# A change to a kernel

A Trainium2 kernel in raw Bass. Each change is traced through the code before it is run; then its result is given, and at the end why.

## The inputs

From the reference program:

~~~python
D_MODEL = 1024
BATCH = 1
SEQ = 256
DEPTH = 2
MLA_HEADS = 8
QK_NOPE_DIM = 64
QK_ROPE_DIM = 32
QK_HEAD_DIM = QK_NOPE_DIM + QK_ROPE_DIM
V_HEAD_DIM = 64
Q_LORA_RANK = 384
KV_LORA_RANK = 256
ROPE_THETA = 10000.0
Q_BLOCK = 128
RWKV_HEAD_DIM = 64
RWKV_HEADS = 4
RWKV_WIDTH = RWKV_HEADS * RWKV_HEAD_DIM
DECAY_LORA = 64
AAA_LORA = 64
GATE_LORA = 128
MV_LORA = 32
GN_EPS = 64e-5
CONV_WIDTH = 256
CONV_K = 3
D_FF = 4 * D_MODEL
N_BRANCH = 3
NORM_EPS = 1e-6
GATE_COLS = N_BRANCH * D_MODEL
MLA_COLS = Q_LORA_RANK + KV_LORA_RANK + QK_ROPE_DIM
RWKV_COLS = 3 * RWKV_WIDTH + DECAY_LORA + AAA_LORA + GATE_LORA
CONV_COLS = 3 * CONV_WIDTH
IN_COLS = GATE_COLS + MLA_COLS + RWKV_COLS + CONV_COLS
DEPTH_2 = 4
N_MIXERS = 4
N_CONV_LAYERS = (DEPTH_2 + 3) // 4
N_HGRN_LAYERS = (DEPTH_2 + 2) // 4
N_MLSTM_LAYERS = (DEPTH_2 + 1) // 4
N_SB_LAYERS = DEPTH_2 // 4
D_FF_2 = 2816
FFN_CONV = 3
CONV_WIDTH_2 = 31
HGRN_EXPAND = 128
HGRN_HEADS = D_MODEL // HGRN_EXPAND
def setup_inputs(seed=0):
    out = dict(first_inputs(seed))
    for name, value in second_inputs(seed + 1).items():
        if name != "x":
            out[name + "_2"] = value
    return out
def setup_inputs(seed=0):
    import zlib
    import numpy as np
    out = dict(_drawn_inputs(seed))
    spreads = {}
    factors = {'mla_q_a_norm': 8.0,
     'mla_kv_a_norm': 4.709,
     'mla_q_norm': 7.91,
     'mla_k_norm': 8.0,
     'rwkv_w2': 4.899,
     'rwkv_a0': 3.551,
     'rwkv_k_k': 3.542,
     'rwkv_k_a': 2.685,
     'rwkv_ln_w': 3.17,
     'rwkv_ln_b': 7.543,
     'rwkv_v_mu': 3.002,
     'rwkv_v0': 6.682,
     'ffn_conv_b_2': 6.168,
     'cc_b_pw1_2': 8.0,
     'cc_dw_b_2': 8.0,
     'cc_ln_g_2': 8.0,
     'cc_ln_b_2': 25.398,
     'cc_b_pw2_2': 8.0,
     'hg_lb_logits_2': 8.0,
     'hg_norm_g_2': 8.0,
     'ml_conv_b_2': 8.0,
     'ml_w_gates_2': 7.732,
     'ml_norm_g_2': 7.789,
     'ml_skip_2': 8.0}
    for name, (base, spread) in spreads.items():
        noise = np.random.default_rng([zlib.crc32(name.encode()), seed]).standard_normal(out[name].shape)
        drawn = base * np.exp(spread * noise) if base else spread * noise
        out[name] = jnp.asarray(drawn.astype(out[name].dtype))
    for name, factor in factors.items():
        out[name] = (out[name] * factor).astype(out[name].dtype)
    return out
~~~

## The kernel

This version passes the check below. Parts that the changes do not touch are left out, as marked.

~~~python
from contextlib import ExitStack, contextmanager
import numpy as np
import concourse.bass as bass
from concourse import mybir
F32 = mybir.dt.float32
I32 = mybir.dt.int32
F32R = mybir.dt.float32r
ALU = mybir.AluOpType
ACT = mybir.ActivationFunctionType
AX = mybir.AxisListType
P = 128
T = 256
NT = T // P
D = 1024
KD = D // P
L1 = 2
H_MLA, D_NOPE, D_ROPE, D_V = 8, 64, 32, 64
D_QK = D_NOPE + D_ROPE
# ... lines 19 to 29 left out
GN_EPS = 64e-5
RMS_EPS = 1e-6
LN_EPS = 1e-5
ROPE_THETA = 10000.0
L2 = 4
# ... lines 35 to 43 left out
RING = 6
# ... lines 45 to 49 left out
ARENA = 28672
ARENA_CUTS = (8192, 16384, 26624)
BANK = 512
MAGIC = 12582912.0
TWO_PI = 2.0 * np.pi
PI2_HI = 6.28125
PI2_MID = float(np.float32(round((TWO_PI - PI2_HI) * 2**21) / 2**21))
PI2_LO = float(np.float32(TWO_PI - PI2_HI - PI2_MID))
PI = float(np.nextafter(np.float32(np.pi), np.float32(0)))
BIG = 3.0e38
NEG = -1.0e30
H0, OA, OB, OC, WORK = (n * KD * T for n in range(5))
H0_LOW = ARENA - KD * T
V_FIRST = H0_LOW - N_PAIRS * T
class Block:
    def __init__(self, array, lead, rows, cols, diagonal=False, pad=0, k=0):
        self.pad, self.low = pad, 0
        self.array, self.lead, self.rows, self.cols, self.diagonal = array, lead, rows, cols, diagonal
# ... lines 68 to 77 left out
        self.width, self.side, self.ends_unit, self.number, self.quarter = UNIT, True, True, number, quarter
# ... lines 79 to 85 left out
        for quarter in reversed(range(4)):
# ... lines 87 to 219 left out
    def add(self, name, array, index, n, rows=P):
# ... lines 221 to 223 left out
def parameter_columns():
# ... lines 225 to 253 left out
    c.add("lb", "hg_lb_logits_2", (), L2 * KD)
# ... lines 255 to 258 left out
    c.add("ml_skip", "ml_skip_2", (0,), K_ML)
    c.add("b_if", "ml_b_gates_2", (0,), 2, H_ML)
    c.parts.append(("ml_w_gates_2", (0,), 3 * K_ML, None, c.n))
    c.at["w_if"] = (c.n, 3 * K_ML * 2 * H_ML)
# ... lines 263 to 274 stand in the diff
        "incl": np.concatenate([p <= f, np.ones((P, P)), p <= f], 1),
        "strict": np.concatenate([p < f, np.ones((P, P)), p < f], 1),
# ... lines 277 to 286 stand in the diff
        parts["level", n] = (p // (2 * w) == f // (2 * w)) & (p % (2 * w) < w) & (f % (2 * w) >= w)
    half = D_ROPE // 2
    for k in range(half):
        parts["freq"][[D_NOPE + k, D_NOPE + half + k, D_QK + half + k], 0] = np.float32(ROPE_THETA ** (-(k * 2.0 / D_ROPE)))
        parts["freq"][D_QK + k, 0] = -parts["freq"][D_NOPE + k, 0]
# ... lines 292 to 299 left out
    return at, np.concatenate([np.asarray(a, np.float32) for a in parts.values()], 1)
class Chip:
    def __init__(self, nc, ctx, stream, groups, columns, constants, n_units):
        self.nc, self.stream, self.groups, self.columns, self.constants = nc, stream, groups, columns, constants
        self.n_units = n_units
        def sb(name, n, dt=F32):
            return ctx.enter_context(nc.sbuf_tensor(name, [P, n], dt))
# ... lines 307 to 316 left out
        self.upper = sb_rounded_too("upper", CHUNKS * CHUNK)
        self.x = sb("x", KD * T)
        self.cols = sb("cols", columns.n)
        self.const = sb("const", sum(n for _, n in constants.values()))
        self.ada = sb("ada", L2 * 6 * KD)
        self.ada_sum = sb("ada_sum", PIECE)
        self.small = sb("small", 176)
        self.stat = sb("stat", 8 * T)
        self.cos, self.pos = sb("cos", T), sb("pos", T, I32)
        self.arena = sb_rounded_too("arena", ARENA, ARENA_CUTS)
        self.silu_c = self.small[:, 144:152]
        self.lb, self.lb_rest = self.small[:, 48:56], self.small[:, 56:64]
# ... lines 329 to 331 left out
        self.loaded = [ctx.enter_context(nc.semaphore(f"unit_loaded_{i}")) for i in range(RING)]
        self.weights = Weights(self, ctx)
    def col(self, name, k=0, n=1, rows=P):
        at, count = self.columns.at[name]
        assert k + n <= count
        return self.cols[0:rows, at + k:at + k + n]
    def con(self, name, rows=P, cols=None):
        at, n = self.constants[name]
        return self.const[0:rows, at:at + (cols or n)]
    def bank(self, i, n=BANK, rows=P, at=0):
        return self.psum[0:rows, i * BANK + at:i * BANK + at + n]
# ... lines 343 to 351 left out
    def rounded(self, ap):
        pitch, parts = self.rounded_tensors[ap.tensor.name]
        row, col = divmod(ap.offset, pitch)
# ... lines 355 to 359 left out
    def whole(self, ap):
        return self.rounded(ap).bitcast(F32)
    def split(self, upper, lower):
        return self.rounded(upper), self.rounded(lower)
    def load_unit(self, sp, u):
        slot = u % RING
        sp.dma_start(self.ring[:, slot * UNIT:(slot + 1) * UNIT], self.stream[u]).then_inc(self.loaded[slot], 16)
# ... lines 367 to 369 left out
    def wait_loaded(self, eng, unit):
        eng.wait_ge(self.loaded[unit % RING], 16 * (unit // RING + 1))
class Weights:
    def __init__(self, chip, ctx):
        self.chip = chip
        self.chunks, self.splits = cut_chunks(chip.groups)
        signal = lambda name: ctx.enter_context(chip.nc.semaphore(name))
        self.upper_ready, self.lower_ready, self.used = signal("upper_ready"), signal("lower_ready"), signal("chunks_used")
        self.pieces_taken, self.ada_ready, self.ada_taken = signal("pieces_taken"), signal("ada_ready"), signal("ada_taken")
        self.uppers = self.lowers = self.finished = 0
# ... lines 380 to 395 left out
    def refill(self, sp, blocks):
        chip, per = self.chip, UNIT // PIECE
        ended = [(b.unit, self.pieces_taken, (b.number * 4 + b.quarter + 1) * per) if b.side
                 else (b.unit, self.used, b.chunk.index + 1) for b in blocks if b.ends_unit]
        for unit, signal, count in sorted(ended, key=lambda e: e[0]):
            if unit + RING < chip.n_units:
                sp.wait_ge(signal, count)
                chip.load_unit(sp, unit + RING)
    def place(self, c):
        at, to = (c.unit % RING) * UNIT + c.at, (c.order % CHUNKS) * CHUNK
        return self.chip.ring[:, at:at + c.width], self.chip.upper[:, to:to + c.width]
    def parts(self, b):
        at = (b.chunk.order % CHUNKS) * CHUNK + b.at - b.chunk.at
        return self.chip.split(self.chip.upper[0:b.height, at:at + b.width], self.chip.weight(b))
    def due(self, done, reached):
        if done == len(self.splits):
            return False
        units = [self.splits[done].unit] + [side.unit for side, _, _ in self.pieces.get(done, ())]
# ... lines 414 to 421 stand in the diff
                act.wait_ge(self.used, self.splits[self.uppers - CHUNKS].index + 1)
# ... lines 423 to 430 stand in the diff
            dve.tensor_tensor(self.chip.rounded(raw), raw, self.chip.whole(upper),
                              ALU.subtract).then_inc(self.lower_ready, 1)
            self.lowers += 1
# ... lines 434 to 436 left out
        chip = self.chip
        for side, j, (k, _, place) in self.pieces.get(order, ()):
# ... lines 439 to 453 left out
        chip = self.chip
# ... lines 455 to 461 left out
    def finish(self, dve, number):
        chip = self.chip
# ... lines 464 to 469 left out
        got, bias = chip.bank(self.bank_of[number], KD), chip.col(("ada_b", lead), which * KD, KD)
# ... lines 471 to 485 left out
class Stage:
    def __init__(self, block, semaphores):
        self.block, self.free = block, list(semaphores)
    def signals(self, *names):
        return [self.free.pop(0) for _ in names]
@contextmanager
def fused(chip):
    used, other = chip.semaphores.sets[chip.semaphores.turn], chip.semaphores.sets[1 - chip.semaphores.turn]
    chip.semaphores.turn = 1 - chip.semaphores.turn
    with chip.nc.Block(no_gpsimd_drain=True) as block:
        @block.gpsimd
        def _(pool):
            pool.sem_clear(range(other[0].num, other[-1].num + 1))
        yield Stage(block, used)
@contextmanager
def stage(chip, *names):
    with fused(chip) as st:
        yield (st.block, *st.signals(*names))
class Chain:
    def __init__(self, eng, done):
        self.eng, self.done, self.counts = eng, done, {}
    def __call__(self, ins, done=None):
        done = done or self.done
        self.counts[done.num] = self.counts.get(done.num, 0) + 1
# ... lines 510 to 512 left out
    for _ in dims:
        ap = ap.unsqueeze(len(ap.shape))
    return ap.broadcast_to(list(ap.shape[:len(ap.shape) - len(dims)]) + list(dims))
def over(ap, n):
    ap = ap.unsqueeze(1)
    return ap.broadcast_to([ap.shape[0], n] + list(ap.shape[2:]))
def project(chip, st, name, nk, epilogue, x=None, rhs=None, per=1, x_ready=None, entry=None, after=None, free=None,
            inserts=None):
    w, block = chip.weights, st.block
# ... lines 522 to 526 left out
    act_done, dve_done, dve_chain = st.signals("act_done", "dve_done", "dve_chain")
# ... lines 528 to 534 left out
    def _(sp):
        w.refill(sp, chip.groups[name])
# ... lines 537 to 585 left out
        def _(act):
            for i in range(steps):
                act_step(act, i)
    if "dve" not in given:
        @block.vector
        def _(dve):
            for i in range(steps):
                dve_step(dve, i)
            ending(dve)
    return s
def split_tiles(st, src, x, n, rows_ready=None):
    upper_ready, lower_ready = st.signals("x_upper_ready", "x_lower_ready")
    @st.block.scalar
    def _(act):
        for k in range(n):
            act.activation(x[0][:, k, :], src[:, k, :], ACT.Identity).then_inc(upper_ready, 1)
    @st.block.vector
    def _(dve):
        for k in range(n):
            dve.wait_ge(upper_ready, k + 1)
            dve.tensor_tensor(x[1][:, k, :], src[:, k, :], x[0][:, k, :].bitcast(F32),
                              ALU.subtract).then_inc(lower_ready, 1)
# ... lines 608 to 611 left out
        def _(act):
            for i in range(steps):
                s["act_step"](act, i)
                act.wait_ge(s["ready"], s["through"](i))
                d = dst(i)
                lo = d.base_partition()
                act.activation(d, banks(i)[0][lo:lo + d.shape[0]], ACT.Identity).then_inc(s["free"], 1)
        return "act"
    return epilogue
def project_tokens(chip, name, src, nk, dst, x=None):
# ... lines 622 to 626 left out
        def _(sp):
            w.refill(sp, blocks)
# ... lines 629 to 651 left out
        def _(act):
            for n in range(n_groups):
                end = blocks[(n + 1) * nk - 1].chunk.index
                if x:
                    w.act(act, end - 1)
                act.wait_ge(w.used, end + 1)
                act.activation(dst(0, n), chip.bank(n * NT, blocks[n * nk].width), ACT.Identity)
        @block.vector
        def _(dve):
            for n in range(n_groups):
                end = blocks[(n + 1) * nk - 1].chunk.index
                if x:
                    w.dve(dve, end - 1)
                dve.wait_ge(w.used, end + 1)
                dve.tensor_copy(dst(1, n), chip.bank(n * NT + 1, blocks[n * nk].width))
def norm(chip, src, dst, scratch, groups, n, rows, eps, gain, bias=None, center=False, after=None, func=None):
    size = float(n * rows)
    count = groups * n
    rstd = chip.stat[0:rows, 0:groups * T]
# ... lines 671 to 734 left out
    for _ in range(n):
# ... lines 736 to 739 left out
    act.activation(rstd, var, ACT.Ln, bias=chip.con(("eps", eps))).then_inc(root_ready, 1)
    act.wait_ge(root_ready, 1)
    act.activation(rstd, rstd, ACT.Exp, scale=-0.5).then_inc(root_ready, 1)
def add_and_norm(chip, st, name, nk, x, gain, h, x_ready=None, entry=None):
    w, block = chip.weights, st.block
    xs = chip.x[:, :].rearrange("p (c t) -> p c t", t=T)
    squares = chip.place(OA, KD, T)
    total, rstd = chip.stat[:, 2 * T:3 * T], chip.stat[:, 3 * T:4 * T]
    squared, summed, whole_ready, upper_ready, lower_ready, var_ready, root_ready = st.signals(
        "squared", "summed", "whole_ready", "x_upper_ready", "x_lower_ready", "var_ready", "root_ready")
    upper, lower = h
    def sums(pe):
        ones = chip.con("ones")
        pe.wait_ge(summed, KD - 3)
        pe.matmul(chip.bank(2, T), ones, total, start=True, stop=False)
# ... lines 755 to 759 left out
    def epilogue(block, s, banks, steps):
        @block.scalar
        def _(act):
            def square(i):
                act.wait_ge(s["free"], i + 1)
                act.activation(squares[:, i, :], xs[:, i, :], ACT.Square, scale=1.0 / 32).then_inc(squared, 1)
# ... lines 766 to 773 left out
            if gain:
                act.wait_ge(var_ready, 1)
                root_of(chip, act, rstd, chip.bank(2, T), RMS_EPS, root_ready)
            for k in range(KD if gain else 0):
                act.wait_ge(whole_ready, k + 1)
                act.activation(chip.rounded(upper[:, k, :]), lower[:, k, :], ACT.Identity).then_inc(upper_ready, 1)
        @block.vector
        def _(dve):
            chain = Chain(dve, s["dve_chain"])
            def add_squares(i):
                dve.wait_ge(squared, i + 1)
# ... lines 785 to 798 left out
            dve.wait_ge(root_ready, 2)
            def lower_of(k):
                dve.wait_ge(upper_ready, k + 1)
                dve.tensor_tensor(chip.rounded(lower[:, k, :]), lower[:, k, :], chip.whole(upper[:, k, :]),
                                  ALU.subtract).then_inc(lower_ready, 1)
            for k in range(KD):
                dve.scalar_tensor_tensor(lower[:, k, :], xs[:, k, :], gain(k), rstd, ALU.mult,
                                         ALU.mult).then_inc(whole_ready, 1)
                if k:
                    lower_of(k - 1)
            lower_of(KD - 1)
# ... lines 810 to 848 stand in the diff
def latents(chip):
    return chip.place(WORK, 3, T), chip.place(WORK + 768, 2, T)
def mla_places(chip):
    upper = chip.place(WORK + 1536, 5, T)
    k = chip.place(WORK + 4864, H_MLA, T)
# ... lines 854 to 860 stand in the diff
    squares = chip.place(WORK + 6912, 5, T)
    rstd = chip.stat[:, 2 * T:4 * T]
    table = chip.place(WORK + 16384, T)
    pe_rows, both_rows = slice(D_NOPE, D_QK), slice(D_NOPE, P)
    table_ready, var_ready, turned_ready, root_ready, whole_ready, upper_ready, lower_ready = st.signals(
        "table_ready", "var_ready", "turned_ready", "root_ready", "whole_ready", "latent_upper_ready",
        "latent_lower_ready")
    whole = lambda j: cq[:, j, :] if j < 3 else ckv[:, j - 3, :]
    gain = lambda j: chip.col(("q_a", l), j) if j < 3 else chip.col(("kv_a", l), j - 3)
    def norms(block, s, banks, steps):
        @block.scalar
# ... lines 872 to 877 stand in the diff
                if i < 5:
                    size = R_Q if i < 3 else R_KV
                    act.activation(whole(i), banks(i)[0], ACT.Identity)
                    act.activation(squares[:, i, :], banks(i)[0], ACT.Square, scale=size ** -0.5).then_inc(s["free"], 1)
                else:
                    act.activation(pe_square[pe_rows], banks(i)[0][pe_rows], ACT.Square,
                                   scale=D_QK ** -0.5).then_inc(s["act_done"], 1)
            act.wait_ge(var_ready, 1)
            act.activation(rstd, chip.bank(0), ACT.Ln, bias=chip.con(("eps", RMS_EPS))).then_inc(root_ready, 1)
            act.wait_ge(root_ready, 1)
            act.activation(rstd, rstd, ACT.Exp, scale=-0.5).then_inc(root_ready, 1)
            for j in range(5):
                act.wait_ge(whole_ready, j + 1)
                act.activation(chip.rounded(upper[:, j, :]), whole(j), ACT.Identity).then_inc(upper_ready, 1)
            act.wait_ge(turned_ready, 1)
            for n in range(2):
                heads = slice(n * H_MLA // 2, (n + 1) * H_MLA // 2)
                act.activation(key[both_rows, heads, :], over(chip.bank(1, T)[both_rows], H_MLA // 2), ACT.Identity)
            w.act(act, s["last"])
        @block.vector
# ... lines 898 to 903 stand in the diff
            dve.wait_ge(s["act_done"], 1)
            dve.wait_ge(table_ready, 1)
            dve.tensor_tensor(pe_turned[both_rows], banks(5)[0][both_rows], table[both_rows],
                              ALU.mult).then_inc(s["free"], 1)
            s["ending"](dve)
            def lower_of(j):
                dve.wait_ge(upper_ready, j + 1)
                dve.tensor_tensor(chip.rounded(whole(j)), whole(j), chip.whole(upper[:, j, :]),
                                  ALU.subtract).then_inc(lower_ready, 1)
            dve.wait_ge(root_ready, 2)
# ... lines 914 to 921 left out
    w = chip.weights
    free, = st.signals("banks_free")
    def sums(pe):
        ones = chip.con("ones")
        pe.wait_ge(free, 5)
        for j in range(5):
# ... lines 928 to 977 stand in the diff
    upper, k, pe_square, _ = mla_places(chip)
    q = chip.place(WORK + 2816, H_MLA, T)
    q_squares = chip.place(WORK + 6912, H_MLA, T, rows=D_QK)
    k_squares = chip.place(WORK + 8960, H_MLA, T, rows=D_NOPE)
    v = chip.place(WORK + 11264, NT, H_MLA * D_V)
    rstd = chip.place(WORK + 15360, H_MLA, T)
    table = chip.place(WORK + 14336, T)
# ... lines 985 to 990 left out
    factor, top, shift, total = (chip.small[:, at:at + 16] for at in (0, 16, 32, 80))
    square_scale = D_QK ** -0.5
    with fused(chip) as st:
# ... lines 994 to 997 left out
        def _(pool):
            pool.tensor_scalar(table, chip.cos[:, :], chip.col(("q_norm", l)), None, ALU.mult).then_inc(table_ready, 1)
        def queries(block, s, banks, steps):
            @block.scalar
            def _(act):
                for i in range(steps):
                    s["act_step"](act, i)
                    act.wait_ge(s["ready"], s["through"](i))
                    act.activation(q_squares[:, i, :], banks(i)[0][0:D_QK], ACT.Square,
                                   scale=square_scale).then_inc(s["act_done"], 1)
            @block.vector
            def _(dve):
                for i in range(steps):
# ... lines 1011 to 1014 left out
                    dve.tensor_tensor(q[:, i, :], banks(i)[0], table, ALU.mult).then_inc(s["free"], 1)
# ... lines 1016 to 1020 left out
            def _(act):
                for i in range(steps):
                    s["act_step"](act, i)
                    act.wait_ge(s["ready"], s["through"](i))
                    act.activation(k_squares[:, i, :], banks(i)[0][0:D_NOPE], ACT.Square,
                                   scale=square_scale).then_inc(s["act_done"], 1)
            @block.vector
            def _(dve):
                for i in range(steps):
                    s["dve_step"](dve, i)
                    dve.wait_ge(s["act_done"], i + 1)
                    dve.tensor_scalar(k[0:D_NOPE, i, :], banks(i)[0][0:D_NOPE], chip.col(("k_norm", l))[0:D_NOPE], None,
                                      ALU.mult).then_inc(s["free"], 1)
                s["ending"](dve)
# ... lines 1035 to 1042 left out
        def _(sp):
            w.refill(sp, blocks)
# ... lines 1045 to 1108 left out
        stat = lambda ap, g: ap[:, of_group(g)]
# ... lines 1110 to 1158 left out
            def lower_of(g):
                dve.wait_ge(upper_ready, g + 1)
                dve.tensor_tensor(chip.rounded(o[:, g, :]), out(g), chip.whole(o_upper[:, g, :]),
                                  ALU.subtract).then_inc(lower_ready, 1)
# ... lines 1163 to 1225 left out
    col = lambda name, p: chip.col((name, l), p)
# ... lines 1227 to 1252 left out
        def _(dve):
            if l:
                dve.tensor_scalar(rest_v, chip.col(("v_mu", l), rows=R_MV), -1.0, 1.0, ALU.mult, ALU.add)
            dve.tensor_scalar(rest, chip.col(("mu", l), 0, 8), -1.0, 1.0, ALU.mult, ALU.add).then_inc(rest_ready, 1)
# ... lines 1257 to 1294 left out
        def _(sp):
            for name, _, _ in loras:
                w.refill(sp, chip.groups[name, l])
# ... lines 1298 to 1469 left out
        def _(pool):
            for n, (dst, mask) in enumerate(((ak, "strict"), (rb, "incl"), (rk, "incl"))):
                pool.wait_ge(copied, n + 1)
                pool.tensor_tensor(dst, dst, over(chip.con(mask, cols=P), N), ALU.mult).then_inc(masked, 1)
# ... lines 1474 to 1515 left out
        y_ready, mean_ready, centred, squared, var_ready, root_ready, whole_ready, upper_ready, lower_ready = st.signals(
            "y_ready", "mean_ready", "centred", "squared", "var_ready", "root_ready", "whole_ready", "y_upper_ready",
            "y_lower_ready")
# ... lines 1519 to 1578 left out
        rstd = sw
# ... lines 1580 to 1668 left out
def merge_branches(chip, l):
# ... lines 1670 to 1673 left out
    with fused(chip) as st:
        whole_ready, upper_ready, lower_ready = st.signals("whole_ready", "merged_upper_ready", "merged_ready")
        def gates(block, s, banks, steps):
# ... lines 1677 to 1694 left out
            def _(dve):
                chain = Chain(dve, s["dve_chain"])
                def lower_of(i):
                    dve.wait_ge(upper_ready, i + 1)
                    dve.tensor_tensor(chip.rounded(merged[:, i, :]), merged[:, i, :],
                                      chip.whole(merged_upper[:, i, :]), ALU.subtract).then_inc(lower_ready, 1)
# ... lines 1701 to 1717 left out
        x_ready = add_and_norm(chip, st, ("w_out", l), KD, chip.split(merged_upper, merged),
                               lambda k: chip.col(("mlp_norm", l), k), out, x_ready=lower_ready, entry=entry)
        relu = [chip.stat[:, b * T:(b + 1) * T] for b in range(2)]
        relu_ready, whole_ready, upper_ready, inner_ready = st.signals("relu_ready", "whole_ready", "inner_upper_ready",
                                                                       "inner_ready")
        def squared_relu(block, s, banks, steps):
# ... lines 1724 to 1739 left out
            def _(dve):
                def lower_of(i):
                    dve.wait_ge(upper_ready, i + 1)
                    dve.tensor_tensor(chip.rounded(inner[:, i, :]), inner[:, i, :], chip.whole(inner_upper[:, i, :]),
                                      ALU.subtract).then_inc(inner_ready, 1)
# ... lines 1745 to 1750 left out
                lower_of(steps - 1)
                s["ending"](dve)
            return "act dve"
        went_up = project(chip, st, ("up", l), KD, squared_relu, x=chip.split(*out), x_ready=x_ready)
        def entry(pe, step):
            pe.wait_ge(went_up["free"], F1 // P - 3 + step)
        gain = (lambda k: chip.col(("attn_norm", l + 1), k)) if l + 1 < L1 else None
        x_ready = add_and_norm(chip, st, ("down", l), F1 // P, chip.split(inner_upper, inner), gain, out,
# ... lines 1759 to 1800 stand in the diff
def modulated(chip):
    return slot2(chip, 0), slot2(chip, 13)
def modulate(chip, i, j):
    x = chip.x[:, :].rearrange("p (c t) -> p c t", t=T)
    upper, lower = modulated(chip)
    with stage(chip, "whole_ready", "upper_ready") as (block, whole_ready, upper_ready):
        @block.vector
        def _(dve):
            for k in range(KD):
                dve.tensor_scalar(lower[:, k, :], x[:, k, :], ada_col(chip, i, 3 * j + 1, k),
                                  ada_col(chip, i, 3 * j, k), ALU.mult, ALU.add).then_inc(whole_ready, 1)
            for k in range(KD):
                dve.wait_ge(upper_ready, k + 1)
                dve.tensor_tensor(chip.rounded(lower[:, k, :]), lower[:, k, :], chip.whole(upper[:, k, :]), ALU.subtract)
        @block.scalar
        def _(act):
            for k in range(KD):
                act.wait_ge(whole_ready, k + 1)
                act.activation(chip.rounded(upper[:, k, :]), lower[:, k, :], ACT.Identity).then_inc(upper_ready, 1)
def add_and_center(chip, st, i, j, name, nk, x, x_ready=None, entry=None, bias=None):
    w, block = chip.weights, st.block
    xs = chip.x[:, :].rearrange("p (c t) -> p c t", t=T)
    squares = slot2(chip, 1)
    upper, lower = modulated(chip)
    scaled = [chip.stat[:, b * T:(b + 1) * T] for b in range(2)]
    total, rstd = chip.stat[:, 2 * T:3 * T], chip.stat[:, 3 * T:4 * T]
    gain, shift = chip.col(("post_g", i, j), 0, KD), chip.col(("post_b", i, j), 0, KD)
# ... lines 1828 to 1831 left out
    free, summed, mean_ready, centred, squared, var_ready, root_ready, normed, upper_ready, lower_ready = st.signals(
        "banks_free", "summed", "mean_ready", "centred", "squared", "var_ready", "root_ready", "normed", "x_upper_ready",
        "x_lower_ready")
    def statistics(pe):
        ones = chip.con("ones")
        pe.wait_ge(summed, KD - 2)
        pe.matmul(chip.bank(1, T), ones, total, start=True, stop=False)
        keep_busy(chip, pe, 1)
        pe.wait_ge(free, KD)
        pe.matmul(chip.bank(1, T), ones, xs[:, KD - 1, :], start=False, stop=True).then_inc(mean_ready, 1)
        keep_busy(chip, pe, 2)
        for k in range(KD):
            pe.wait_ge(squared, k + 1)
# ... lines 1845 to 1848 left out
    def epilogue(block, s, banks, steps):
        @block.scalar
        def _(act):
# ... lines 1852 to 1861 left out
            for k in range(KD if not last else 0):
                act.wait_ge(normed, k + 1)
                act.activation(chip.rounded(upper[:, k, :]), xs[:, k, :], ACT.Identity, scale=h_gain[:, k:k + 1],
                               bias=h_bias[:, k:k + 1]).then_inc(upper_ready, 1)
# ... lines 1866 to 1907 left out
            def lower_of(k):
                dve.wait_ge(upper_ready, k + 1)
                dve.tensor_tensor(chip.rounded(lower[:, k, :]), lower[:, k, :], chip.whole(upper[:, k, :]),
                                  ALU.subtract).then_inc(lower_ready, 1)
# ... lines 1912 to 1919 left out
    project(chip, st, name, nk, epilogue, x=x, x_ready=x_ready, entry=entry, after=statistics, free=free)
# ... lines 1921 to 1928 left out
    started, gate_ready, whole_ready, upper_ready, inner_ready = st.signals(
        "conv_started", "gate_ready", "whole_ready", "inner_upper_ready", "inner_ready")
# ... lines 1931 to 1975 left out
            def lower_of(m):
                dve.wait_ge(upper_ready, m + 1)
                dve.tensor_tensor(chip.rounded(inner[:, m, :]), inner[:, m, :], chip.whole(inner_upper[:, m, :]),
                                  ALU.subtract).then_inc(inner_ready, 1)
# ... lines 1980 to 2001 left out
    on_pool, on_dve, on_pe = range(0, 1), range(1, 6), range(6, KD)
# ... lines 2003 to 2092 left out
    norm(chip, conv, conv, slot2(chip, 12), 1, KD, P, LN_EPS, gain=lambda k: chip.col("cc_g", k),
         bias=lambda k: chip.col("cc_b", k), center=True, func=ACT.Silu)
# ... lines 2095 to 2101 left out
    w, block = chip.weights, st.block
# ... lines 2103 to 2110 left out
    restart_ready, forgets_ready, logs_ready, v_ready, exponents_ready, exps_ready, multiplied = st.signals(
        "restart_ready", "forgets_ready", "logs_ready", "v_ready", "exponents_ready", "exps_ready", "multiplied")
    @block.gpsimd
    def _(pool):
        pool.memset(t2, 1.0).then_inc(restart_ready, 1)
        pool.wait_ge(restart_ready, 1)
        pool.memset(chunks(t2)[:, :, 0:1], 0.0).then_inc(restart_ready, 1)
# ... lines 2118 to 2147 left out
    def _(sp):
        w.refill(sp, blocks)
# ... lines 2150 to 2175 left out
    def _(dve):
        for n in range(2):
            w.dve(dve, ends[n] - 1)
            dve.wait_ge(w.used, ends[n] + 1)
            dve.tensor_copy(v[:, 1, n * BANK:(n + 1) * BANK], chip.bank(v_bank(n, 1))).then_inc(v_ready, 1)
        w.dve(dve, ends[1])
    def queries(block, s, banks, steps):
        @block.scalar
        def _(act):
            for c in range(steps):
                s["act_step"](act, c)
                act.wait_ge(s["ready"], s["through"](c))
                act.activation(q[:, c, :], banks(c)[0], ACT.Silu).then_inc(s["free"], 1)
# ... lines 2189 to 2262 left out
    squares, rstd = slot2(chip, 9), slot2(chip, 10)
# ... lines 2264 to 2389 left out
            def lower_of(n):
                dve.wait_ge(upper_ready, n + 1)
                dve.tensor_tensor(chip.rounded(o[:, pairs[n], :]), o[:, pairs[n], :], chip.whole(o_upper[:, pairs[n], :]),
                                  ALU.subtract)
# ... lines 2394 to 2447 left out
        used, before = chip.weights.used, blocks[0].chunk.index
        @block.sync
        def _(sp):
            chip.weights.refill(sp, blocks)
# ... lines 2452 to 2465 left out
        def _(act):
            for m in range(K_ML):
                act.wait_ge(used, before + m + 1)
                act.activation(vf[:, m, :], chip.bank(m % 4, T), ACT.Identity).then_inc(features_taken, 1)
        @block.vector
        def _(dve):
            for m in range(K_ML):
                dve.wait_ge(used, before + m + 1)
                dve.tensor_copy(v[:, :, m * P:(m + 1) * P],
                                chip.bank(4 + m % 4, T).rearrange("p (a b) -> p a b", b=P)).then_inc(tokens_taken, 1)
# ... lines 2476 to 2609 left out
    norm(chip, hc, hc, k, H_ML, per_head, P, LN_EPS, gain=lambda n: chip.col("ml_norm", n), center=True,
         after=lambda chain, m: chain.eng.scalar_tensor_tensor(hc[:, m, :], xc[:, m, :], chip.col("ml_skip", m),
                                                               hc[:, m, :], ALU.mult, ALU.add))
# ... lines 2613 to 2615 left out
        whole_ready, upper_ready, lower_ready = st.signals("whole_ready", "x_upper_ready", "x_lower_ready")
# ... lines 2617 to 2634 left out
                def lower_of(m):
                    dve.wait_ge(upper_ready, m + 1)
                    dve.tensor_tensor(chip.rounded(hc[:, m, :]), hc[:, m, :], chip.whole(hc_upper[:, m, :]),
                                      ALU.subtract).then_inc(lower_ready, 1)
# ... lines 2639 to 2769 left out
def second_network(chip):
    modulate(chip, 0, 0)
    for i, mixer in enumerate(MIXERS):
        out = mixer(chip, i)
        with fused(chip) as st:
            name, nk, x, x_ready, entry = out(st)
            x_ready = add_and_center(chip, st, i, 0, name, nk, x, x_ready=x_ready, entry=entry)
            x_ready = conv_ffn(chip, st, i, x_ready)
            if i + 1 < L2:
                MIXER_INPUTS[i + 1](chip, st, i + 1, x_ready)
# ... lines 2780 to 2787 stand in the diff
        with stage(chip) as (block,):
            @block.sync
            def _(sp):
                sp.dma_start(out, chip.x[:, :]).then_inc(chip.out_written, 16)
                sp.wait_ge(chip.out_written, 16)
def features_first(a, rows=P):
    return a.reshape(-1, rows).T
def kernel(**inputs):
# ... lines 2796 to 2798 left out
    n_units = place_weights(groups)
# ... lines 2800 to 2817 left out
    cols = np.zeros((P, columns.n), np.float32)
# ... lines 2819 to 2827 left out
    constants, const = shape_constants()
    x = np.asarray(inputs["x"])
    x = np.ascontiguousarray(x[0].reshape(T, KD, P).transpose(2, 1, 0)).reshape(P, KD * T)
    positions = np.ascontiguousarray(inputs["positions"])
# ... lines 2832 to 2841 left out
~~~

## The check

Each version is built for the chip and then run in the instruction-level simulator with its race detector on. The run must end, and the outputs must be finite and agree with the reference within bounds. A version can fail by a data race, a semaphore race, a deadlock, NaN or inf, wrong values, a read of memory that it has not written, or a refusal by the build. The simulator fills memory that was never written with NaN and refuses most reads of bytes that still belong to an earlier tile.

## Change 1, to the kernel above

~~~diff
--- before.py
+++ after.py
@@ -263,12 +263,17 @@
     c.n += 3 * K_ML * 2 * H_ML
     return c
 N_LEVELS = 7
+FIRST = P + 6
 def shape_constants():
     i = np.arange(P)
     p, f = i[:, None], i[None, :]
     parts = {
+        "ones": np.ones((P, P)),
+        **{("eps", e): np.full((P, 1), e) for e in (RMS_EPS, LN_EPS, GN_EPS)},
+        "freq": np.zeros((P, 1)),
+        "quarter": np.where((p >= D_NOPE) & (p < D_QK), 0.25, 0.0),
+        "right_angle": np.where((p >= D_NOPE) & (p < D_QK), np.pi / 2, 0.0),
         "ident": p == f,
-        "ones": np.ones((P, P)),
         "heads": p // D_RW == f // D_RW,
         "causal_add": np.concatenate([np.zeros((P, P)), np.where(f <= p, 0.0, NEG)], 1),
         "fold": (p % D_ROPE == f % D_ROPE) & (p >= D_NOPE),
@@ -277,10 +282,6 @@
         "from_here": p >= f,
         "chunk": (p <= f) & (p // C_HG == f // C_HG),
         "sel": np.zeros((P, H_ML * P + 2 * H_ML)),
-        "freq": np.zeros((P, 1)),
-        "quarter": np.where((p >= D_NOPE) & (p < D_QK), 0.25, 0.0),
-        "right_angle": np.where((p >= D_NOPE) & (p < D_QK), np.pi / 2, 0.0),
-        **{("eps", e): np.full((P, 1), e) for e in (RMS_EPS, LN_EPS, GN_EPS)},
     }
     for n in range(N_LEVELS):
         w = 1 << n
@@ -414,8 +415,8 @@
         if any(unit >= RING and self.unit_end[unit - RING] > reached for unit in units):
             return False
         return done < CHUNKS or self.splits[done - CHUNKS].index <= reached
-    def act(self, act, reached):
-        while self.due(self.uppers, reached):
+    def act(self, act, reached, limit=None):
+        while self.due(self.uppers, reached) and (limit is None or self.uppers < limit):
             c = self.splits[self.uppers]
             self.chip.wait_loaded(act, c.unit)
             if self.uppers >= CHUNKS:
@@ -423,8 +424,8 @@
             raw, upper = self.place(c)
             act.activation(self.chip.rounded(upper), raw, ACT.Identity).then_inc(self.upper_ready, 1)
             self.uppers += 1
-    def dve(self, dve, reached):
-        while self.due(self.lowers, reached):
+    def dve(self, dve, reached, limit=None):
+        while self.due(self.lowers, reached) and (limit is None or self.lowers < limit):
             c = self.splits[self.lowers]
             dve.wait_ge(self.upper_ready, c.order + 1)
             raw, upper = self.place(c)
@@ -810,39 +811,127 @@
         return "act dve"
     project(chip, st, name, nk, epilogue, x=x, x_ready=x_ready, entry=entry, after=sums if gain else None)
     return lower_ready
-def first_norm(chip, st, gain, h):
-    block = st.block
+def load_inputs(chip, st, x_in, cols_in, const_in, positions):
+    x_loaded, first_loaded, gains_loaded, pos_loaded, cols_loaded, const_loaded = loaded = st.signals(
+        "x_loaded", "first_constants_loaded", "gains_loaded", "pos_loaded", "cols_loaded", "const_loaded")
+    @st.block.sync
+    def _(sp):
+        sp.dma_start(chip.x[:, :], x_in).then_inc(x_loaded, 16)
+        sp.dma_start(chip.const[:, 0:FIRST], const_in[:, 0:FIRST]).then_inc(first_loaded, 16)
+        sp.dma_start(chip.cols[:, 0:KD], cols_in[:, 0:KD]).then_inc(gains_loaded, 16)
+        sp.dma_start(chip.pos[D_NOPE:P, :], positions.broadcast_to([P - D_NOPE, T])).then_inc(pos_loaded, 16)
+        for u in range(2):
+            chip.load_unit(sp, u)
+        sp.dma_start(chip.cols[:, KD:], cols_in[:, KD:]).then_inc(cols_loaded, 16)
+        sp.dma_start(chip.const[:, FIRST:], const_in[:, FIRST:]).then_inc(const_loaded, 16)
+        for u in range(2, RING):
+            chip.load_unit(sp, u)
+    return loaded
+def first_norm(chip, st, gain, h, loaded):
+    w, block = chip.weights, st.block
+    x_loaded, first_loaded, gains_loaded, pos_loaded, cols_loaded, const_loaded = loaded
     xs = chip.x[:, :].rearrange("p (c t) -> p c t", t=T)
-    squares, rstd = chip.place(OA, KD, T), chip.stat[:, 3 * T:4 * T]
-    squared, whole_ready, upper_ready, lower_ready, var_ready, root_ready = st.signals(
-        "squared", "whole_ready", "x_upper_ready", "x_lower_ready", "var_ready", "root_ready")
+    squares, rstd, zeros = chip.place(OA, KD, T), chip.stat[:, 3 * T:4 * T], chip.stat[:, 0:T]
+    squared, whole_ready, upper_ready, lower_ready, var_ready, root_ready, dve_chain, angles_ready, zeros_ready = st.signals(
+        "squared", "whole_ready", "x_upper_ready", "x_lower_ready", "var_ready", "root_ready", "dve_chain",
+        "angles_ready", "zeros_ready")
     upper, lower = h
+    lo, hi = D_NOPE, P
+    ang, turns = chip.place(OB, T)[lo:hi], chip.place(OB + T, T)[lo:hi]
+    table = chip.cos[lo:hi, :]
+    angle = lambda name: chip.con(name)[lo:hi]
     @block.tensor
     def _(pe):
+        pe.wait_ge(zeros_ready, 1)
+        for _ in range(5):
+            pe.matmul(chip.bank(0, T), zeros[:, 0:P], zeros, start=True, stop=True)
+        pe.wait_ge(first_loaded, 16)
         for k in range(KD):
             pe.wait_ge(squared, k + 1)
             ins = pe.matmul(chip.bank(2, T), chip.con("ones"), squares[:, k, :], start=(k == 0), stop=(k == KD - 1))
         ins.then_inc(var_ready, 1)
+        for _ in range(4):
+            pe.matmul(chip.bank(0, T), zeros[:, 0:P], zeros, start=True, stop=True)
     @block.scalar
     def _(act):
+        act.wait_ge(zeros_ready, 1)
+        act.activation(chip.small[:, 168:169], zeros[:, 0:1], ACT.Ln, bias=zeros[:, 1:2])
+        act.wait_ge(x_loaded, 16)
         for k in range(KD):
             act.activation(squares[:, k, :], xs[:, k, :], ACT.Square, scale=1.0 / 32).then_inc(squared, 1)
+        w.act(act, -1, 1)
+        act.wait_ge(first_loaded, 16)
         act.wait_ge(var_ready, 1)
         root_of(chip, act, rstd, chip.bank(2, T), RMS_EPS, root_ready)
         for k in range(KD):
             act.wait_ge(whole_ready, k + 1)
             act.activation(chip.rounded(upper[:, k, :]), lower[:, k, :], ACT.Identity).then_inc(upper_ready, 1)
+            w.act(act, -1, 2 + k // 2)
     @block.vector
     def _(dve):
+        chain = Chain(dve, dve_chain)
+        dve.memset(zeros, 0.0).then_inc(zeros_ready, 1)
+        dve.memset(chip.cos[0:lo, :], 1.0)
+        dve.wait_ge(first_loaded, 16)
+        dve.wait_ge(pos_loaded, 16)
+        chain(dve.tensor_copy(ang, chip.pos[lo:hi, :]))
+        chain(dve.tensor_scalar(ang, ang, angle("freq"), None, ALU.mult))
+        chain(dve.tensor_scalar(turns, ang, 1.0 / TWO_PI, angle("quarter"), ALU.mult, ALU.add))
+        chain(dve.tensor_scalar(turns, turns, MAGIC, None, ALU.add))
+        chain(dve.tensor_scalar(turns, turns, -MAGIC, None, ALU.add))
+        chain(dve.scalar_tensor_tensor(table, turns, -PI2_HI, ang, ALU.mult, ALU.add))
+        chain(dve.scalar_tensor_tensor(table, turns, -PI2_MID, table, ALU.mult, ALU.add))
+        chain(dve.scalar_tensor_tensor(table, turns, -PI2_LO, table, ALU.mult, ALU.add))
+        chain(dve.tensor_scalar(table, table, angle("right_angle"), None, ALU.add))
+        dve.tensor_scalar(table, table, -PI, PI, ALU.max, ALU.min).then_inc(angles_ready, 1)
+        w.dve(dve, -1, 1)
+        def lower_of(k):
+            dve.wait_ge(upper_ready, k + 1)
+            dve.tensor_tensor(chip.rounded(lower[:, k, :]), lower[:, k, :], chip.whole(upper[:, k, :]),
+                              ALU.subtract).then_inc(lower_ready, 1)
+        dve.wait_ge(gains_loaded, 16)
         dve.wait_ge(root_ready, 2)
         for k in range(KD):
             dve.scalar_tensor_tensor(lower[:, k, :], xs[:, k, :], gain(k), rstd, ALU.mult,
                                      ALU.mult).then_inc(whole_ready, 1)
-        for k in range(KD):
-            dve.wait_ge(upper_ready, k + 1)
-            dve.tensor_tensor(chip.rounded(lower[:, k, :]), lower[:, k, :], chip.whole(upper[:, k, :]),
-                              ALU.subtract).then_inc(lower_ready, 1)
-    return lower_ready
+            if k:
+                lower_of(k - 1)
+                w.dve(dve, -1, 1 + k // 2)
+        lower_of(KD - 1)
+    return lower_ready, (angles_ready, cols_loaded, const_loaded)
+def conditioning(chip, st, angles_ready, cols_loaded, const_loaded):
+    table = chip.cos[D_NOPE:P, :]
+    logits = chip.col("lb", 0, L2 * KD).rearrange("p (l c) -> p l c", c=KD)
+    shares = chip.small[:, 72:104].rearrange("p (l c) -> p l c", c=KD)
+    top = chip.small[:, 104:112]
+    shifted, exps_ready, cosines_ready, dve_chain = st.signals("shifted", "exps_ready", "cosines_ready", "bounds_chain")
+    def on_act(act):
+        act.wait_ge(angles_ready, 1)
+        act.activation(table, table, ACT.Sin).then_inc(cosines_ready, 1)
+        act.wait_ge(cols_loaded, 16)
+        act.activation(chip.silu_c, chip.col("c", 0, KD), ACT.Silu)
+        act.wait_ge(shifted, 1)
+        act.activation(shares, shares, ACT.Exp).then_inc(exps_ready, 1)
+    def on_dve(dve):
+        chain = Chain(dve, dve_chain)
+        dve.wait_ge(cols_loaded, 16)
+        chain(dve.tensor_tensor(top, logits[:, 0, :], logits[:, 1, :], ALU.max))
+        for l in range(2, L2):
+            chain(dve.tensor_tensor(top, top, logits[:, l, :], ALU.max))
+        dve.tensor_tensor(shares, logits, over(top, L2), ALU.subtract).then_inc(shifted, 1)
+    def bounds(dve):
+        chain = Chain(dve, dve_chain)
+        chain.counts[dve_chain.num] = L2 - 1
+        dve.wait_ge(exps_ready, 1)
+        chain(dve.tensor_tensor(top, shares[:, 0, :], shares[:, 1, :], ALU.add))
+        for l in range(2, L2):
+            chain(dve.tensor_tensor(top, top, shares[:, l, :], ALU.add))
+        chain(dve.reciprocal(top, top))
+        chain(dve.tensor_tensor(chip.lb, shares[:, 1, :], top, ALU.mult))
+        dve.tensor_scalar(chip.lb_rest, chip.lb, -1.0, 1.0, ALU.mult, ALU.add)
+    def on_pe(pe):
+        pe.wait_ge(const_loaded, 16)
+    return on_act, on_dve, bounds, on_pe, cosines_ready
 def plain_project(chip, name, rhs, nk, dst):
     with fused(chip) as st:
         project(chip, st, name, nk, store_with_act(dst), rhs=rhs)
@@ -854,7 +943,7 @@
     pe_square = chip.place(WORK + 11008, T)
     pe_turned = chip.place(WORK + 16128, T)
     return upper, k, pe_square, pe_turned
-def mla_latents(chip, st, l, x_ready):
+def mla_latents(chip, st, l, x_ready, opening=None):
     h = chip.split(chip.place(H0, KD, T), chip.place(H0_LOW, KD, T))
     cq, ckv = latents(chip)
     upper, key, pe_square, pe_turned = mla_places(chip)
@@ -872,6 +961,8 @@
         def _(act):
             for i in range(steps):
                 s["act_step"](act, i)
+                if opening and i == 0:
+                    opening[0](act)
                 if i == 3:
                     load_roots(chip, act)
                 act.wait_ge(s["ready"], s["through"](i))
@@ -898,6 +989,12 @@
         def _(dve):
             for i in range(steps):
                 s["dve_step"](dve, i)
+                if opening and i == 0:
+                    opening[1](dve)
+                if opening and i == 2:
+                    opening[2](dve)
+            if opening:
+                dve.wait_ge(opening[4], 1)
             dve.wait_ge(s["ready"], s["through"](5))
             dve.tensor_scalar(table[both_rows], chip.cos[both_rows, :], chip.col(("k_norm", l))[both_rows], None,
                               ALU.mult).then_inc(table_ready, 1)
@@ -928,50 +1025,12 @@
             ins = pe.matmul(chip.bank(0, T, at=0 if j < 3 else T), ones, squares[:, j, :], start=(j in (0, 3)),
                             stop=(j in (2, 4)))
         ins.then_inc(var_ready, 1)
+        if opening:
+            opening[3](pe)
         pe.wait_ge(free, 6)
         pe.matmul(chip.bank(1, T)[both_rows], chip.con("fold")[both_rows, 0:D_NOPE], pe_turned[both_rows], start=True,
                   stop=True).then_inc(turned_ready, 1)
     project(chip, st, ("mla_in", l), KD, norms, x=h, x_ready=x_ready, after=sums, free=free)
-def load_inputs(chip, x_in, cols_in, const_in, positions):
-    with stage(chip, "inputs_loaded") as (block, inputs_loaded):
-        @block.sync
-        def _(sp):
-            sp.wait_ge(inputs_loaded, 64)
-            for u in range(min(RING, chip.n_units)):
-                chip.load_unit(sp, u)
-        @block.scalar
-        def _(act):
-            act.dma_start(chip.const[:, :], const_in).then_inc(inputs_loaded, 16)
-            act.dma_start(chip.x[:, :], x_in).then_inc(inputs_loaded, 16)
-            act.dma_start(chip.cols[:, :], cols_in).then_inc(inputs_loaded, 16)
-            act.dma_start(chip.pos[D_NOPE:P, :],
-                          positions.broadcast_to([P - D_NOPE, T])).then_inc(inputs_loaded, 16)
-            act.wait_ge(inputs_loaded, 64)
-    with stage(chip, "dve_chain", "angles_ready") as (block, dve_chain, angles_ready):
-        lo, hi = D_NOPE, P
-        ang = chip.place(0, T)[lo:hi]
-        turns = chip.place(T, T)[lo:hi]
-        table = chip.cos[lo:hi, :]
-        angle = lambda name: chip.con(name)[lo:hi]
-        @block.vector
-        def _(dve):
-            chain = Chain(dve, dve_chain)
-            dve.memset(chip.cos[0:lo, :], 1.0)
-            chain(dve.tensor_copy(ang, chip.pos[lo:hi, :]))
-            chain(dve.tensor_scalar(ang, ang, angle("freq"), None, ALU.mult))
-            chain(dve.tensor_scalar(turns, ang, 1.0 / TWO_PI, angle("quarter"), ALU.mult, ALU.add))
-            chain(dve.tensor_scalar(turns, turns, MAGIC, None, ALU.add))
-            chain(dve.tensor_scalar(turns, turns, -MAGIC, None, ALU.add))
-            chain(dve.scalar_tensor_tensor(table, turns, -PI2_HI, ang, ALU.mult, ALU.add))
-            chain(dve.scalar_tensor_tensor(table, turns, -PI2_MID, table, ALU.mult, ALU.add))
-            chain(dve.scalar_tensor_tensor(table, turns, -PI2_LO, table, ALU.mult, ALU.add))
-            chain(dve.tensor_scalar(table, table, angle("right_angle"), None, ALU.add))
-            chain(dve.tensor_scalar(table, table, -PI, PI, ALU.max, ALU.min))
-            dve.tensor_copy(turns, ang).then_inc(angles_ready, 1)
-        @block.scalar
-        def _(act):
-            act.wait_ge(angles_ready, 1)
-            act.activation(table, table, ACT.Sin)
 def mla_branch(chip, l):
     w = chip.weights
     cq, ckv = latents(chip)
@@ -1759,42 +1818,19 @@
                                x_ready=inner_ready, entry=entry)
         if l + 1 < L1:
             mla_latents(chip, st, l + 1, x_ready)
+def first_block(chip, *inputs):
+    with fused(chip) as st:
+        loaded = load_inputs(chip, st, *inputs)
+        out = chip.place(H0, KD, T), chip.place(H0_LOW, KD, T)
+        x_ready, waits = first_norm(chip, st, lambda k: chip.col(("attn_norm", 0), k), out, loaded)
+        mla_latents(chip, st, 0, x_ready, conditioning(chip, st, *waits))
 def first_layer(chip, l):
-    if l == 0:
-        with fused(chip) as st:
-            out = chip.place(H0, KD, T), chip.place(H0_LOW, KD, T)
-            x_ready = first_norm(chip, st, lambda k: chip.col(("attn_norm", l), k), out)
-            mla_latents(chip, st, l, x_ready)
     mla_branch(chip, l)
     rwkv_and_conv(chip, l)
     merge_branches(chip, l)
 SLOT = KD * T
 def slot2(chip, i, *dims, at=0, rows=P):
     return chip.place(SLOT * i + at, *(dims or (KD, T)), rows=rows)
-def prepare_conditioning(chip):
-    logits = chip.col("lb", 0, L2 * KD).rearrange("p (l c) -> p l c", c=KD)
-    shares = chip.small[:, 72:104].rearrange("p (l c) -> p l c", c=KD)
-    top = chip.small[:, 104:112]
-    with stage(chip, "dve_chain", "shifted", "exps_ready") as (block, dve_chain, shifted, exps_ready):
-        @block.scalar
-        def _(act):
-            act.activation(chip.silu_c, chip.col("c", 0, KD), ACT.Silu)
-            act.wait_ge(shifted, 1)
-            act.activation(shares, shares, ACT.Exp).then_inc(exps_ready, 1)
-        @block.vector
-        def _(dve):
-            chain = Chain(dve, dve_chain)
-            chain(dve.tensor_tensor(top, logits[:, 0, :], logits[:, 1, :], ALU.max))
-            for l in range(2, L2):
-                chain(dve.tensor_tensor(top, top, logits[:, l, :], ALU.max))
-            dve.tensor_tensor(shares, logits, over(top, L2), ALU.subtract).then_inc(shifted, 1)
-            dve.wait_ge(exps_ready, 1)
-            chain(dve.tensor_tensor(top, shares[:, 0, :], shares[:, 1, :], ALU.add))
-            for l in range(2, L2):
-                chain(dve.tensor_tensor(top, top, shares[:, l, :], ALU.add))
-            chain(dve.reciprocal(top, top))
-            chain(dve.tensor_tensor(chip.lb, shares[:, 1, :], top, ALU.mult))
-            dve.tensor_scalar(chip.lb_rest, chip.lb, -1.0, 1.0, ALU.mult, ALU.add)
 def ada_col(chip, i, which, k, n=1):
     at = (i * 6 + which) * KD + k
     return chip.ada[:, at:at + n]
@@ -2780,8 +2816,7 @@
 def build(nc, x_in, cols_in, const_in, stream, positions, out, groups, columns, constants, n_units):
     with ExitStack() as ctx:
         chip = Chip(nc, ctx, stream, groups, columns, constants, n_units)
-        load_inputs(chip, x_in, cols_in, const_in, positions)
-        prepare_conditioning(chip)
+        first_block(chip, x_in, cols_in, const_in, positions)
         for l in range(L1):
             first_layer(chip, l)
         second_network(chip)
~~~

### Trace

1. The hunks, in order.
- `FIRST = P + 6`; the constants are reordered so `ones`, three `eps`, `freq`, `quarter`, `right_angle` lead.
- `Weights.act` and `Weights.dve` gain `limit`.
- `load_inputs` moves onto SP inside the fused block, with six semaphores and split loads of `const` and `cols`.
- `first_norm` gains `zeros` = `stat[:, 0:T]`, warm-up matmuls into bank 0, a warm-up `Ln` into `small[:, 168:169]`, the angle chain at `OB`, early weight splits, and an interleaved `lower_of`.
- `conditioning` holds `Sin`, `Silu`, `Exp` and the `lb` chain; `mla_latents` runs these through `opening`.
- The old load, angle and conditioning stages go, and with them their three block boundaries. `first_block` fuses everything.

2. Does `FIRST` cover the early constants? `ones` is columns 0–127, `eps` 128–130, `freq` 131, `quarter` 132, `right_angle` 133: 134 = P + 6. PE, ACT and DVE each run `wait_ge(first_loaded, 16)` before their first read. `fold` lies beyond 134; `opening[3](pe)` waits `const_loaded` just ahead of that matmul. Each of the six loads has its own semaphore, so 16 means that load landed.

3. Does `cols[:, 0:KD]` hold `gain(k)`? That needs `("attn_norm", 0)` at column 0; those lines of `parameter_columns` are left out. `q_a`, `kv_a`, `k_norm`, `lb` and `c` are read after `wait_ge(cols_loaded, 16)` in `on_dve` or `on_act`.

4. Does DVE read `xs` before it lands? DVE never waits `x_loaded`. It waits `root_ready` 2, which follows `var_ready`, which follows `squared` 1..8, which ACT raises after `act.wait_ge(x_loaded, 16)`. The chain orders the read.

5. The warm-up `Ln`. `act.activation(chip.small[:, 168:169], zeros[:, 0:1], ACT.Ln, bias=zeros[:, 1:2])` runs after `zeros_ready` 1, so both operands are written, and both are 0.0. The argument is 0·1 + 0 = 0, and ln 0 is −inf. The Trainium skill, "ScalarE activation tables: per-element evaluation and per-set limits", states that a ±0 argument after the affine step returns the function's special result; it does not give the value for `Ln`. The mathematical value is not finite, and it is written to 128 partitions of `small`, column 168 of 176. The other printed `Ln` calls carry `bias=chip.con(("eps", eps))` on a non-negative variance, so this is the only printed one with argument zero. No printed line reads column 168; the printed slices of `small` end at 152. The value is therefore on the way and not in an output, on every schedule, as ACT's first instruction.

6. The warm-up matmuls. Five write `bank(0, T)` with `start=True, stop=True` from `zeros`, fp32 [128,128] by [128,256], 1 KiB of a 2 KiB bank. The statistic accumulates in bank 2 with `start=(k == 0)`, and ACT reads bank 2 after `var_ready` while four more warm-ups write bank 0, a different bank. The next writers of bank 0 are matmuls; the Trainium skill, "PSUM — Partial Sum Buffer", states that matmuls start and complete in program order. `mla_latents` uses `stat[:, 2T:4T]`, clear of `zeros` at 0–255. Its `Ln` overwrites the first `rstd` (768–1023) after its own `var_ready`, behind the projection, which waits on `x_ready`, raised after DVE's reads of that `rstd`.

7. The angle scratch. `OA` = 2048 to 4095 holds `squares`; `ang` is 4096–4351 and `turns` 4352–4607; `H0` is 0–2047, `H0_LOW` = 28672 − 2048 = 26624, `WORK` = 8192. Nothing overlaps. Every step is chained, and the unchained clamp raises `angles_ready` itself. `Sin` waits on it and raises `cosines_ready`; DVE waits `opening[4]` before reading `chip.cos[both_rows, :]`. The memset of `cos[0:64]` touches other partitions and is first read in `mla_branch`, a later block.

8. Early splits: a cycle? ACT calls `w.act(act, -1, 1)` (split 0), then at trip k the limit 2 + k // 2: k=0 gives split 1, k=2 split 2, k=4 split 3, k=6 split 4, subject to `due`. With `reached` = −1, `due` stops at `done == CHUNKS`, so no wait on `used` is issued. DVE's limit is 1 before the loop, then 1 + k // 2: k=1 nothing, k=2 split 1, k=4 split 2, k=6 split 3, k=7 nothing. At DVE trip 2, split 1 needs weight `upper_ready` 2, raised after ACT trip 0, which needs `whole_ready` 1. At trip 6, split 3 follows ACT trip 4, needing `whole_ready` 5 with 7 already issued. `lower_of(k - 1)` needs ACT trip k−1, needing `whole_ready` k, issued. SP's eight-plus loads carry no wait and precede `refill`. No cycle appears.

9. Side pieces. Lines 434 to 453, which handle `self.pieces` and may read `silu_c` or `cols`, are left out. `silu_c` is now written at step i == 0 of `mla_latents` with no increment attached, after seven splits, where a block boundary used to order it. Whether an order this early has pieces cannot be decided from the printed lines. The body of `load_roots` is likewise among lines left out.

10. The bounds chain. `on_dve` chains 1 + 2 = 3 max steps on `bounds_chain`, count 3 = L2 − 1, so `chain.counts[dve_chain.num] = L2 - 1` resumes correctly at 4. The subtract raises `shifted`; ACT's `Exp` waits on it and raises `exps_ready`; `bounds` waits on that before rewriting `top`, so the subtract's read of `top` is complete. For a cycle: ACT stalls at i == 0 on `shifted`, DVE reaches `on_dve` after `dve_step(dve, 0)`, whose splits ACT's `act_step(act, 0)` issued earlier under the same `due`; DVE at i == 2 waits `exps_ready`, raised at ACT's i == 0. `shares` 72–103 and `top` 104–111 stay clear of `lb` 48–63.

11. Semaphore supply. The block takes 6 + 9 + 4 = 19, then 7 + 1 in `mla_latents` and at least 3 in `project`: 30 or more, against 17 or more before. The size of a set is left out; the merge block already chains five stages on one set.

12. Weighing. The loads, counts and bank uses close on printed waits, the thinnest being DVE's read of `xs`, closed through `root_ready` 2. The `silu_c` order and the column of `attn_norm` stay undecided. The one fault that the printed lines show on every schedule, and the earliest in time, is `Ln` of zero writing −inf into `small[:, 168:169]`. It reaches no printed reader, so a pass remains possible if only outputs are tested for finiteness. The forecast is a non-finite value met on the way.

Verdict before the run: it produces NaN or inf (chance of passing: 36 in 100).

### Result

The version produced NaN or inf.

~~~text
NonfiniteError: dt.float32@stat_set:[[2048, 128], [1, 1]]_acted has 128 nonfinite elements, 100%
~~~

## Trying a fix

Step 5 found it: the input in `stat_set`, pitch 2048 (`8 * T`), 128 rows of one element, is `zeros[:, 0:1]`; the warm-up `Ln` acts on 0 and gives 128 nonfinite results. It can take a written positive bias, counted before ACT reads it.

~~~diff
--- before.py
+++ after.py
@@ -833,4 +833,5 @@
     xs = chip.x[:, :].rearrange("p (c t) -> p c t", t=T)
     squares, rstd, zeros = chip.place(OA, KD, T), chip.stat[:, 3 * T:4 * T], chip.stat[:, 0:T]
+    one = chip.stat[:, T:T + 1]
     squared, whole_ready, upper_ready, lower_ready, var_ready, root_ready, dve_chain, angles_ready, zeros_ready = st.signals(
         "squared", "whole_ready", "x_upper_ready", "x_lower_ready", "var_ready", "root_ready", "dve_chain",
@@ -855,6 +856,6 @@
     @block.scalar
     def _(act):
-        act.wait_ge(zeros_ready, 1)
-        act.activation(chip.small[:, 168:169], zeros[:, 0:1], ACT.Ln, bias=zeros[:, 1:2])
+        act.wait_ge(zeros_ready, 2)
+        act.activation(chip.small[:, 168:169], zeros[:, 0:1], ACT.Ln, bias=one)
         act.wait_ge(x_loaded, 16)
         for k in range(KD):
@@ -872,4 +873,5 @@
         chain = Chain(dve, dve_chain)
         dve.memset(zeros, 0.0).then_inc(zeros_ready, 1)
+        dve.memset(one, 1.0).then_inc(zeros_ready, 1)
         dve.memset(chip.cos[0:lo, :], 1.0)
         dve.wait_ge(first_loaded, 16)
~~~

The warm-up now takes ln(0 + 1) = 0 in all 128 partitions. ACT waits for both memsets; PE still needs only the first, and the second increment follows it on DVE. Column 256 of `stat` lies outside `zeros` and both printed `rstd` ranges of this block. The remaining risk is a hidden fault: the order of `silu_c` against side pieces, the place of `attn_norm` or the semaphore supply. A pass is the likelier outcome. Chance of passing: 80 in 100.

The patched version passed the check.

The run confirms that the patched version passes the check; it was not run on a chip. The patch cures the fault: the warm-up `Ln` stays and now takes an argument of 1. The patch keeps the rest of the change: ACT's first instruction waits for a second, one-column memset, and column 256 of `stat` is written. No other printed `Ln` has an argument of zero, so none needs mending. That left-out lines never touch that column is not proven by the print.

## Why change 1 failed

The message names the result of the activation itself, not a later read or an output: the simulator stops where an activation gives a non-finite result. Before the change there was no warm-up activation here, and the other printed `Ln` calls carry an `eps` bias on a non-negative variance.

On a chip, not run, the Trainium skill, "ScalarE activation tables: per-element evaluation and per-set limits", says a zero argument returns a special result held in the table; no printed line reads column 168, so likely the checker alone objects.

The trace in hindsight. The forecast was right, and step 5 decided it. Step 8 is loose but not false with "SP's eight-plus loads": six input loads and six `load_unit` calls make 12. Step 11's counts hold: the old block took 6 + 7 + 1 + 3 = 17, and the new one at least 30. Step 12's doubt, that a pass remained possible if only outputs are tested, is settled by the message. Steps 3, 9 and 11 rested on left-out lines; the patched version keeps those lines, so the `attn_norm` column, the `silu_c` order and the semaphore supply raise no objection in the simulator.

To carry over. When a change adds an activation, even a warm-up whose result seems unused, compute scale·input + bias and the function's value there: `Ln` at 0 is non-finite, and the simulator stops on it even where no printed line reads the destination.
